# A change to a kernel

A Trainium2 kernel in Tile for eight cores. Each change is traced through the code before it is run; then its result is given, and at the end why.

## The inputs

From the reference program:

~~~python
D_MODEL = 1024
BATCH = 1
SEQ = 512
DEPTH = 1
CHUNK = 64
N_MEM = 256
A_HEADS = 8
A_HEAD_DIM = 64
A_WIDTH = A_HEADS * A_HEAD_DIM
DECAY_LORA = 64
AAA_LORA = 64
GATE_LORA = 128
LNX_EPS = 64e-5
B_BLOCKS = 8
B_WIDTH = 512
B_BLOCK_DIM = B_WIDTH // B_BLOCKS
B_CONV = 4
LRU_C = 8.0
X_HEADS = 4
X_HEAD_DIM = D_MODEL // X_HEADS
D_FF = 2816
FFN_CONV = 3
NORM_EPS = 1e-6
RWKV_COLS = 3 * A_WIDTH + DECAY_LORA + AAA_LORA + GATE_LORA
P_IN = RWKV_COLS + 2 * B_WIDTH + 2 * D_MODEL
kernel_name = "hybrid_rwkv7_rglru_gated_block"
~~~

The reference program's inputs, by name, type and shape, before any split over the cores:

~~~text
x: bfloat16 [1, 512, 1024]
mem: bfloat16 [1, 256, 1024]
norm_mix_g: bfloat16 [1, 1024]
w_in: bfloat16 [1, 1024, 4864]
b_in: bfloat16 [1, 4864]
mu_shift: bfloat16 [1, 1792]
w0: bfloat16 [1, 512]
w_lora_up: bfloat16 [1, 64, 512]
a0: bfloat16 [1, 512]
a_lora_up: bfloat16 [1, 64, 512]
g_lora_up: bfloat16 [1, 128, 512]
k_k: bfloat16 [1, 512]
k_a: bfloat16 [1, 512]
r_k: bfloat16 [1, 8, 64]
lnx_g: bfloat16 [1, 512]
lnx_b: bfloat16 [1, 512]
w_branch_a: bfloat16 [1, 512, 1024]
conv_b_w: bfloat16 [1, 4, 512]
conv_b_b: bfloat16 [1, 512]
w_rg_a: bfloat16 [1, 8, 64, 64]
b_rg_a: bfloat16 [1, 512]
w_rg_x: bfloat16 [1, 8, 64, 64]
b_rg_x: bfloat16 [1, 512]
lru_lambda: bfloat16 [1, 512]
w_branch_b: bfloat16 [1, 512, 1024]
w_mix_out: bfloat16 [1, 1024, 1024]
norm_x_g: bfloat16 [1, 1024]
norm_mem_g: bfloat16 [1, 1024]
w_cq: bfloat16 [1, 1024, 1024]
w_ckv: bfloat16 [1, 1024, 2048]
w_co: bfloat16 [1, 1024, 1024]
norm_ffn_g: bfloat16 [1, 1024]
w_ffn_in: bfloat16 [1, 1024, 5632]
ffn_conv_w: bfloat16 [1, 3, 2816]
ffn_conv_b: bfloat16 [1, 2816]
w_ffn_out: bfloat16 [1, 2816, 1024]
norm_final_g: bfloat16 [1024]
~~~

## The kernel

This version passes the check below. Parts that the changes do not touch are left out, as marked.

~~~python
import math
import numpy as np
from concourse import bass, mybir
from concourse.kernels.custom_comms.mesh import (
    tile_mesh_allgather_device,
    tile_mesh_alltoall_device,
    tile_mesh_einops_device,
)
DBG = None
ALL = ("core_a", "core_b", "hbm")
HEAD = ("core_a", "core_b")
G8 = [list(range(8))]
AF = mybir.ActivationFunctionType
OP = mybir.AluOpType
AX = mybir.AxisListType
F16 = mybir.dt.float16
BF = mybir.dt.bfloat16
F32 = mybir.dt.float32
MULT, ADD, SUB, MAX = OP.mult, OP.add, OP.subtract, OP.max
# ... lines 20 to 56 left out
def kernel(tc, ins, outs):
    nc = tc.nc
    V, S, P, T = nc.vector, nc.scalar, nc.gpsimd, nc.tensor
    dbg = DBG or (lambda *a: None)
    I = {k: v[0] if len(v.shape) > 1 and v.shape[0] == 1 else v for k, v in ins.items()}
    with tc.sbuf_pool(name="sb", bufs=1) as sb, tc.psum_pool(name="ps", bufs=1) as pp, tc.manual_schedule(
        engines={T.engine, V.engine, S.engine}
    ):
        rings = {"rg1": 21, "rg2": 14, "rg3": 3, "rg4": 16}
        def mk(shape, dt, name, tag=None):
            return sb.tile(list(shape), dt, name=name, tag=tag or name, bufs=rings.get(tag, 1))
        def bank(name, dt=F32, shape=None, tag="p", bufs=7):
            if shape is None:
                shape = [128, 512 if dt == F32 else 1024]
            return pp.tile(list(shape), dt, name=name, tag=tag, bufs=bufs)
        SYNC = mybir.DependencyInfo(mybir.DependencyClass.Sync, mybir.DependencyReason.DATA)
        def after(inst, dep):
# ... lines 74 to 94 stand in the diff
        def load_wh(a):
            c0 = (0, 512, 1024, 1792, 2304)[a]
# ... lines 97 to 104 stand in the diff
        )
        bl = mk([1, 256], BF, "bl")
# ... lines 107 to 110 left out
        for i, nme in enumerate(["w0", "a0", "k_k", "k_a", "r_k", "lru_lambda"]):
            src = I[nme] if nme == "r_k" else ins[nme]
            (nc.gpsimd if i < 2 else nc.scalar).dma_start(out=prmA[3 + i : 4 + i, :], in_=src[:, :])
        idb = mk([128, 128], BF, "idb")
        V.tensor_copy(idb[:], id16)
        pairm = mk([128, 128], F32, "pairm")
        V.tensor_tensor(
# ... lines 118 to 120 left out
            op=ADD,
        )
        mhalf = mk([128, 4], F32, "mhalf")
# ... lines 124 to 134 stand in the diff
        def token_rstd(ssq, name):
            tp = bank(name + "_tp")
            T.matmul(tp[:, 0:1], pairm[:], ssq[:], start=True, stop=True)
# ... lines 138 to 140 left out
            token_rstd.last = P.tensor_tensor(rs[:], ms[:], mhalf[:, 0:1], op=OP.pow)
            return rs
        junk = mk([128, 512], F32, "junk")
# ... lines 144 to 154 stand in the diff
            tpx[:, 0:512].rearrange("p (c h t) -> p h c t", c=4, h=2),
            bc(gmix.rearrange("p (h c) -> p h c", h=2).unsqueeze(3), [128, 2, 4, 64]),
# ... lines 157 to 175 stand in the diff
        gup = mk([128, 64], BF, "gup")
# ... lines 177 to 188 stand in the diff
            n = 4 if nme == "conv_b_w" else 1
            src = I[nme] if nme == "conv_b_w" else ins[nme]
            q_pool(prmA2[row : row + n, :], src[:, :])
# ... lines 192 to 198 stand in the diff
        q_pool(prmB[30:32, :], ins["ffn_conv_b"][0, 0:256].rearrange("(k p) -> k p", p=128))
        q_pool(prmB[32:35, 0:96], I["ffn_conv_w"][:, 256:352])
        q_pool(prmB[35:36, 0:96], ins["ffn_conv_b"][:, 256:352])
        gfin = mk([128, 512], BF, "gfin")
# ... lines 203 to 219 stand in the diff
                q_sync(
                    wbr[h * 64 : h * 64 + 64, q * 4 : q * 4 + 4],
                    I[nme][q * 256 : q * 256 + 256, :].rearrange("(r p) n -> p r n", p=64),
                )
        wmx = mk([128, 8, 1024], BF, "wmx")
# ... lines 225 to 228 left out
        wco = mk([128, 8, 1024], BF, "wco")
        for q in range(4):
            q_sync(wco[:, q * 2 : q * 2 + 2], I["w_co"][q * 256 : q * 256 + 256, :].rearrange("(k p) n -> p k n", p=128))
        wf, wfo = [], []
        def load_ffn(dep):
            hist.clear()
            hist.extend([dep, dep])
            wf.append(mk([128, 8, 704], BF, "wf", "wkv"))
            for a in range(2):
                q_sync(
                    wf[0][:, :, a * 352 : a * 352 + 352],
                    I["w_ffn_in"][:, bass.ds(pid * 352 + a * 2816, 352)].rearrange("(k p) n -> p k n", p=128),
                )
            wfo.append(mk([128, 3, 1024], BF, "wfo", "wh"))
            q_sync(wfo[0][:, 0:2], I["w_ffn_out"][0:256, :].rearrange("(k p) n -> p k n", p=128))
            q_sync(wfo[0][0:96, 2], I["w_ffn_out"][256:352, :])
# ... lines 245 to 264 left out
        PA = mk([128, 18], F32, "PA")
        col = lambda q: PA[:, q : q + 1]
        (MU_R, MU_K, MU_V, W0, A0, KK, KA, RK, LAM, CW0, CW1, CW2, CW3, CB, BGA, BGX, LG, LB) = range(18)
# ... lines 268 to 275 left out
        V.tensor_tensor(pm(14), pm(13), col(LAM), op=OP.min)
# ... lines 277 to 280 left out
        V.tensor_scalar(pm(15), pm(15), 1.0, None, op0=ADD)
# ... lines 282 to 286 left out
        V.tensor_scalar(pm(17), col(LAM), 0.0, None, op0=OP.min)
# ... lines 288 to 291 left out
        def params2():
            pa2_ps = bank("pa2_ps")
            for h in range(2):
                T.matmul(pa2_ps[h * 64 : h * 64 + 64, 0:9], prmA2[:, :], idb[0:9, 0:9], start=True, stop=True)
# ... lines 296 to 302 stand in the diff
            V.tensor_copy(PB[:], pb_ps[:, 0:38])
        xT = mk([128, 8, 64], BF, "xT")
        def residual():
# ... lines 306 to 311 left out
        def proj_full(name, w, brow, halves=1):
# ... lines 313 to 318 left out
        proj_full.ps = {}
# ... lines 320 to 353 left out
        HV = (slice(0, 64), slice(64, 128))
        gC = mk([128, 256], F16, "gC")
# ... lines 356 to 361 stand in the diff
        kq = mix_a("kT", 1, kps)
        lo1b = mk([128, 512], F16, "lo1b", "rg2")
        S.activation(lo1b[0:64, :], lo1[0:64, :], AF.Tanh)
# ... lines 365 to 389 left out
        L = mk([128, 256], F32, "L", "rg1")
        V.tensor_tensor_scan(L[:], scanm[:], lw[:], 0.0, MULT, ADD)
        eP = mk([128, 4, 64], F32, "eP")
# ... lines 393 to 398 stand in the diff
        V.tensor_scalar(ssm[:], ss_ps[:, 0:256], 1e-24, None, op0=MAX)
# ... lines 400 to 415 left out
        V.scalar_tensor_tensor(ar[:, :, 1:64], k3[:, :, 1:64], pm(10), eP[:, :, 0:63], op0=MULT, op1=MULT)
# ... lines 417 to 425 stand in the diff
        xb_ps = bank("xb_ps")
# ... lines 427 to 429 left out
        S.activation(xb16[:], xb_ps[:, 0:256], AF.Identity, bias=col(CB))
        psq = mk([128, 256], F32, "psq", "rg1")
# ... lines 432 to 440 stand in the diff
        kh16 = mk([128, 4, 64], F16, "kh16", "rg4")
        pend = bc(eP[:, :, 63:64], [128, 4, 64])
        P.tensor_tensor(bh16[:], bt[:], pend, op=MULT)
        P.tensor_tensor(kh16[:], kt[:], pend, op=MULT)
        vT = mix_b("vT", 2, vps, vq, F16)
        dg = mk([128, 4, 64], F32, "dg")
        P.tensor_tensor(dg[:], bc(pairm[:, 0:64].unsqueeze(1), [128, 4, 64]), pend, op=MULT)
# ... lines 448 to 465 stand in the diff
                for k in ks:
# ... lines 467 to 518 stand in the diff
            b = bank("G_ps%d" % q)
            ps = v3(b[:, :])
            for kk in range(4):
                k = q * 4 + kk
                for m in range(2):
# ... lines 524 to 532 stand in the diff
            lo2b = new("lo2b", "rg2", F16, 512)
            S.activation(lo2b[:], R["lo2"][:], AF.Tanh, scale=0.5)
            P.tensor_scalar(lo2b[:], lo2b[:], 0.5, 0.5, op0=MULT, op1=ADD)
        def w_g():
            g_ps = bank("g_ps")
# ... lines 538 to 547 stand in the diff
                T.matmul(ps[:, q * 256 : q * 256 + 256], wrg[:, q, :], xb16[:], start=True, stop=True)
            S.activation(new("tga")[:], ps[:, 0:256], AF.Tanh, bias=pm(11), scale=0.5)
            S.activation(new("tgx")[:], ps[:, 256:512], AF.Tanh, bias=pm(12), scale=0.5)
# ... lines 551 to 561 left out
        def w_py():
            tpy, gpy = new("tpy"), new("gpy")
# ... lines 564 to 566 left out
        def w_ln():
            m2_ = R["m2_"]
            S.preload_act_table_set("natural_log_exp_and_others")
            S.activation(m2_[:], m2_[:], AF.Ln)
# ... lines 571 to 624 stand in the diff
                for f in w:
# ... lines 626 to 628 left out
        def fill(n=1):
            for _ in range(n):
                next(bgw, None)
        def mm8(ps, lhs, rhs, start=True, stop=True):
            for c in range(4):
                for p in HV:
                    T.matmul(ps[p, c, :], lhs(p, c), rhs(p, c), start=start and (stop or c == 0), stop=stop, skip_group_check=True)
        sub = lambda t, q=slice(0, 64): (lambda p, c: t[p, c, q])
        allq = slice(None)
        mrep = lambda m: bc(m.unsqueeze(1), [128, 4, 64])
# ... lines 639 to 645 stand in the diff
            P.tensor_tensor(o[:], raw[:], mrep(mUpi), op=MULT)
        m1 = v3(bank("m1")[:, :])
        mm8(m1, sub(bt), sub(ar, allq))
# ... lines 649 to 654 left out
        def prod(name, lhs, rhs, eng, add=None, n=64):
            b = bank(name + "_ps")
            ps = v3(b[:, 0 : 4 * n], n)
            if add is not None:
                T.matmul(b[:, 0 : 4 * n], id16, f2(add), start=True, stop=False, skip_group_check=True)
            mm8(ps, sub(lhs), sub(rhs, allq), start=add is None)
            o = half(name) if n == 64 else mk([128, 4, n], F16, name, "rg2")
# ... lines 662 to 670 stand in the diff
        mm8(m2, sub(kt), sub(ar, allq))
        X0 = half("X0")
        V.tensor_tensor(X0[:], DT[:], mrep(i2[:]), op=ADD)
# ... lines 674 to 688 left out
        Vt = mk([128, 4, 64], F16, "Vt")
        BK = mk([128, 2, 4, 64], F16, "BK")
        Bh, Kh = BK[:, 0], BK[:, 1]
        RHS = mk([128, 4, 128], F16, "RHS", "rg2")
# ... lines 693 to 699 left out
        S.copy(BK[:].rearrange("p q c t -> p (q c t)"), tk_ps[:, 512:1024])
        fill()
        X3 = prod("X3", D8, X2, vc, add=X2)
# ... lines 703 to 712 stand in the diff
        T.matmul(r3b[:, :], id16, f2(R2), start=True, stop=False, skip_group_check=True)
# ... lines 714 to 720 stand in the diff
        MT = half("MT")
        V.tensor_tensor(MT[:], mt_ps, dg[:], op=ADD)
        z2_ps = v3(bank("z2_ps")[:, 0:256], 64)
        mm8(z2_ps, sub(Kh), sub(Vt), stop=False)
# ... lines 725 to 740 stand in the diff
                T.matmul(st[p, 0:64], MT[p, c, :], Sb[p, c, :], start=True, stop=True)
            V.tensor_tensor(Sb[:, c + 1, :], st[:, 0:64], Z[:, c, :], op=ADD)
            if c == 1:
# ... lines 744 to 750 stand in the diff
                T.matmul(u1[hi, 0:64], M0[hi, 0, :], MT[hi, 1, :], start=True, stop=True)
                T.matmul(u1[hi, 64:128], MT[hi, 1, :], M0[hi, 0, :], start=True, stop=True)
                V.tensor_copy(U[hi, 2, :], u1[hi, 0:64])
                V.tensor_copy(M0[hi, 1, :], u1[hi, 64:128])
                fill(1)
# ... lines 756 to 800 stand in the diff
            last = V.tensor_tensor(
                yAB[0:64, h * 4 : h * 4 + 4, :].rearrange("p c t -> p (c t)"), yg[HV[h], :], gC[HV[h], :], op=ADD
            )
# ... lines 804 to 813 stand in the diff
        x1 = f3(x1b[:, :])
        T.matmul(x1b[:, :], idb[:], xT[:].rearrange("p k t -> p (k t)"), start=True, stop=False, skip_group_check=True)
        mg = mk([128, 8, 64], F16, "mg")
        for q in range(2):
            ps = [bank("br%d%d" % (a, q))[:, 0:256].rearrange("p (m t) -> p m t", m=4) for a in range(2)]
            for m in range(4):
                for r in range(8):
                    for a, p in enumerate(HV):
                        T.matmul(
# ... lines 823 to 827 left out
                            skip_group_check=True,
# ... lines 829 to 842 stand in the diff
        sc_b = bank("sc_ps")
# ... lines 844 to 855 left out
        rs1 = mk([128, 1], F32, "rs1")
        P.tensor_tensor(rs1[:], ms1[:], mhalf[:, 0:1], op=OP.pow)
        sc3 = sc_b[:, :].rearrange("p (a m) -> p a m", a=2)
        mx = mk([128, 2], F32, "mx")
        nb = mk([128, 2], F32, "nb")
        pr = mk([128, 2, 256], F16, "pr", "rg2")
        sm = mk([128, 2], F32, "sm")
# ... lines 863 to 871 stand in the diff
            V.tensor_scalar(pr[:, a, :], pr[:, a, :], sm[:, a : a + 1], None, op0=MULT)
# ... lines 873 to 875 left out
            (V.tensor_copy if a else S.copy)(pT[:, 2 * a : 2 * a + 2].rearrange("p j h t -> p (j h t)"), pt_ps[:, 0:256])
        for a in range(2):
            for hd_ in (a, a + 2):
# ... lines 879 to 885 stand in the diff
                            stop=(r % 2 == 1),
# ... lines 887 to 900 stand in the diff
        for k in range(8):
            T.matmul(ss2[:, 0:64], onesb[:], sq2[:, k, :], start=(k == 0), stop=(k == 7))
        r2 = mk([128, 64], F32, "r2")
        S.activation(r2[:], ss2[:, 0:64], AF.Ln, bias=epsn[:], scale=1.0 / 1024)
        S.activation(r2[:], r2[:], AF.Exp, scale=-0.5)
        h2 = mk([128, 8, 64], F16, "h2", "rg2")
        h2T = mk([128, 2, 4, 512], F16, "h2T", "hT")
# ... lines 908 to 918 stand in the diff
            h = k // 4
            T.matmul(
                x3b[h * 64 : h * 64 + 64, (k % 4) * 128 : (k % 4) * 128 + 128], x2s[:, k, :], id32[:], start=(k % 4 == 0), stop=False, skip_group_check=True
            )
        cols = [(0, 128), (128, 128), (256, 96)]
        def ffn_mm(ps, off, i, q):
            c0, n = cols[i]
# ... lines 926 to 935 left out
        for i, (c0, n) in enumerate(cols):
# ... lines 937 to 945 left out
        for i, (c0, n) in enumerate(cols):
# ... lines 947 to 949 left out
# ... lines 950 to 993 stand in the diff
~~~

## The check

Each version is built for the chip and then run in the instruction-level simulator with its race detector on. The run must end, and the outputs must be finite and agree with the reference within bounds. A version can fail by a data race, a semaphore race, a deadlock, NaN or inf, wrong values, a read of memory that it has not written, or a refusal by the build. The simulator fills memory that was never written with NaN and refuses most reads of bytes that still belong to an earlier tile. Tile gives a tile its slot at its first write; tiles of one tag take their slots in the order in which the code first writes them, while other ready work may be reordered; a deadlock over slots is found when the kernel is built.

## Change 1, to the kernel above

~~~diff
--- before.py
+++ after.py
@@ -74,21 +74,30 @@
             tc.add_manual_dep(inst.ins, dep.ins.name, SYNC, reason="load order")
         win = I["w_in"]
         bin_ = ins["b_in"]
-        S.preload_act_table_set("exp_and_others")
         xo = mk([128, 512], BF, "xo")
         for h in range(2):
-            nc.sync.dma_start(out=xo[h * 64 : h * 64 + 64, :], in_=I["x"][:, h * 512 : h * 512 + 512])
+            (nc.scalar if h else nc.sync).dma_start(out=xo[h * 64 : h * 64 + 64, :], in_=I["x"][:, h * 512 : h * 512 + 512])
+        S.preload_act_table_set("exp_and_others")
         hn = const_table()
         ch = mk([128, hn.shape[1]], F16, "ch")
-        prmB1 = mk([10, 128], BF, "prmB1")
+        prmB1 = mk([18, 128], BF, "prmB1")
         nc.sync.dma_start(out=ch[:], in_=nc.inline_tensor(hn, name="ctab_h")[:, :])
-        nc.scalar.dma_start(out=prmB1[0:8, :], in_=ins["norm_mix_g"][0, :].rearrange("(k p) -> k p", p=128))
-        nc.scalar.dma_start(out=prmB1[8:10, :], in_=ins["mu_shift"][0, 1536:1792].rearrange("(k p) -> k p", p=128))
+        nc.gpsimd.dma_start(out=prmB1[0:8, :], in_=ins["norm_mix_g"][0, :].rearrange("(k p) -> k p", p=128))
+        nc.gpsimd.dma_start(out=prmB1[8:10, :], in_=ins["mu_shift"][0, 1536:1792].rearrange("(k p) -> k p", p=128))
+        nc.gpsimd.dma_start(out=prmB1[10:18, :], in_=ins["norm_mem_g"][0, :].rearrange("(k p) -> k p", p=128))
+        memt = mk([128, 1024], BF, "memt")
+        nc.sync.dma_start(out=memt[:], in_=I["mem"][:, :])
         id16 = ch[:, 0:128]
         mD, mE, mDT, mUp, mUpi = (ch[:, 128 + 64 * q : 192 + 64 * q] for q in range(5))
+        pid = nc.sync.partition_id()
+        wkv = mk([128, 2, 8, 256], BF, "wkv")
+        hd = nc.s_assert_within(pid >> 1, 0, 3, skip_runtime_bounds_check_because="the core index is below 8")
+        load_kv = lambda a: nc.sync.dma_start(
+            out=wkv[:, a], in_=I["w_ckv"][:, bass.ds(hd * 256 + a * 1024, 256)].rearrange("(k p) n -> p k n", p=128)
+        )
+        load_kv(0)
         wl = mk([128, 8, 256], BF, "wl")
         nc.sync.dma_start(out=wl[:], in_=win[:, 1536:1792].rearrange("(k p) n -> p k n", p=128))
-        pid = nc.sync.partition_id()
         wh = mk([128, 5, 8, 64], BF, "wh")
         bh = mk([1, 5, 64], BF, "bh")
         prmA = mk([9, 64], BF, "prmA")
@@ -97,8 +106,6 @@
             return nc.sync.dma_start(
                 out=wh[:, a], in_=win[:, bass.ds(pid * 64 + c0, 64)].rearrange("(k p) n -> p k n", p=128)
             )
-        load_wh(1)
-        load_wh(0)
         nc.sync.dma_start(out=bh[:, 0:3, :], in_=bin_[:, 0:1536].rearrange("o (a n) -> o a n", a=3)[:, :, bass.ds(pid * 64, 64)])
         nc.sync.dma_start(
             out=prmA[0:3, :], in_=ins["mu_shift"][0, 0:1536].rearrange("(a n) -> a n", a=3)[:, bass.ds(pid * 64, 64)]
@@ -124,11 +131,6 @@
         V.memset(mhalf[:], -0.5)
         hT = mk([128, 8, 515], F16, "hT")
         V.memset(hT[:, :, 0:3], 0.0)
-        pb1_ps = bank("pb1_ps")
-        T.matmul(pb1_ps[:, 0:10], prmB1[:, :], idb[0:10, 0:10], start=True, stop=True)
-        PB1 = mk([128, 10], F32, "PB1")
-        V.tensor_copy(PB1[:], pb1_ps[:, 0:10])
-        gmix = PB1[:, 0:8]
         v3 = lambda ap, n=128: ap.rearrange("p (c t) -> p c t", c=4)
         def bc(ap, shape):
             return ap.broadcast_to(list(shape))
@@ -144,11 +146,30 @@
         ssx = mk([128, 1], F32, "ssx")
         S.activation(junk[:], xo[:], AF.Square, accum_out=ssx[:])
         rsx = token_rstd(ssx, "nx")
+        ssm_ = mk([128, 1], F32, "ssm_")
+        jk2 = mk([128, 1024], BF, "jk2", "junk")
+        S.activation(jk2[:], memt[:], AF.Square, accum_out=ssm_[:])
+        V.tensor_scalar(ssm_[:], ssm_[:], 1.0 / 1024, 1e-6, op0=MULT, op1=ADD)
+        rsm = mk([128, 1], F32, "rsm")
+        P.tensor_tensor(rsm[:], ssm_[:], mhalf[:, 0:1], op=OP.pow)
+        pb1_ps = bank("pb1_ps")
+        T.matmul(pb1_ps[:, 0:18], prmB1[:, :], idb[0:18, 0:18], start=True, stop=True)
+        PB1 = mk([128, 18], F32, "PB1")
+        V.tensor_copy(PB1[:], pb1_ps[:, 0:18])
+        gmem = PB1[:, 10:18]
+        gmix = PB1[:, 0:8]
         xn = mk([128, 512], F16, "xn", "rg2")
         V.tensor_scalar(xn[:], xo[:], rsx[:], None, op0=MULT)
         tpx = bank("tpx", F16)
         for c in range(4):
             T.transpose(tpx[:, c * 128 : c * 128 + 128], xn[:, c * 128 : c * 128 + 128], id16)
+        mn = mk([128, 1024], F16, "mn", "Gc")
+        mT = mk([128, 8, 128], F16, "mT")
+        mT_ps = bank("mT_ps", F16)
+        for q in range(2):
+            V.tensor_scalar(mn[:, q * 512 : q * 512 + 512], memt[:, q * 512 : q * 512 + 512], rsm[:], None, op0=MULT)
+            for k in range(q * 4, q * 4 + 4):
+                T.transpose(mT_ps[:, k * 128 : k * 128 + 128], mn[:, k * 128 : k * 128 + 128], id16)
         ho = mk([128, 8, 64], F16, "ho", "rg2")
         ho_i = V.tensor_tensor(
             ho[:].rearrange("p (h c) t -> p h c t", h=2),
@@ -157,19 +178,25 @@
             op=MULT,
         )
         tile_mesh_einops_device(tc, hT[:, :, 3:515], ho[:], repeat="R p k t -> S p k (R t)", replica_groups=G8)
+        V.tensor_tensor(
+            mT[:, 0:4], mT_ps[:, 0:512].rearrange("p (k t) -> p k t", k=4), bc(gmem[:, 0:4].unsqueeze(2), [128, 4, 128]), op=MULT
+        )
+        for k in range(4, 8):
+            S.activation(mT[:, k, :], mT_ps[:, k * 128 : k * 128 + 128], AF.Copy, scale=gmem[:, k : k + 1])
         hist = []
         def q_sync(out, in_):
             i = nc.sync.dma_start(out=out, in_=in_)
             after(i, hist[-2] if len(hist) > 1 else ho_i)
             hist.append(i)
-        def q_act(out, in_):
-            after(nc.scalar.dma_start(out=out, in_=in_), ho_i)
         def q_pool(out, in_):
             after(nc.gpsimd.dma_start(out=out, in_=in_), ho_i)
         pow_i = token_rstd.last
         def late_pool(fn):
             with tc.issue_after(pow_i.ins):
                 fn()
+        for a in (1, 0):
+            after(load_wh(a), ho_i)
+        after(load_kv(1), ho_i)
         for a in (2, 3, 4):
             after(load_wh(a), ho_i)
         after(nc.sync.dma_start(out=bh[:, 3:5, :], in_=bin_[:, 1792:2816].rearrange("o (a n) -> o a n", a=2)[:, :, bass.ds(pid * 64, 64)]), ho_i)
@@ -177,12 +204,8 @@
         gbias = lambda: nc.sync.dma_start(
             out=prmB[36:38, :], in_=bin_[:, 2816:4864].rearrange("o (a n) -> (o a) n", a=2)[:, bass.ds(pid * 128, 128)]
         )
-        q_act(gup[:], I["g_lora_up"][:, :])
         wrg = mk([128, 2, 128], BF, "wrg")
         late_pool(lambda: P.memset(wrg[:], 0.0))
-        for q, nme in enumerate(("w_rg_a", "w_rg_x")):
-            for h in range(2):
-                q_act(wrg[h * 64 : h * 64 + 64, q, h * 64 : h * 64 + 64], ins[nme][0, 0, :, :])
         prmA2 = mk([9, 64], BF, "prmA2")
         row = 0
         for nme in ["conv_b_w", "conv_b_b", "b_rg_a", "b_rg_x", "lnx_g", "lnx_b"]:
@@ -192,7 +215,7 @@
             row += n
         prmB = mk([38, 128], BF, "prmB")
         late_pool(lambda: P.memset(prmB[:], 0.0))
-        for q, nme in enumerate(("norm_mem_g", "norm_x_g", "norm_ffn_g")):
+        for q, nme in ((1, "norm_x_g"), (2, "norm_ffn_g")):
             q_pool(prmB[q * 8 : q * 8 + 8, :], ins[nme][0, :].rearrange("(k p) -> k p", p=128))
         for j in range(3):
             q_pool(prmB[24 + 2 * j : 26 + 2 * j, :], I["ffn_conv_w"][j, 0:256].rearrange("(k p) -> k p", p=128))
@@ -203,17 +226,17 @@
         for h in range(2):
             q_pool(gfin[h * 64 : h * 64 + 64, :], ins["norm_final_g"][h * 512 : h * 512 + 512].partition_broadcast(64))
         after(gbias(), ho_i)
-        memt = mk([128, 1024], BF, "memt")
-        q_sync(memt[:], I["mem"][:, :])
-        wkv = mk([128, 2, 8, 256], BF, "wkv")
-        hd = nc.s_assert_within(pid >> 1, 0, 3, skip_runtime_bounds_check_because="the core index is below 8")
-        for a in range(2):
-            q_sync(wkv[:, a], I["w_ckv"][:, bass.ds(hd * 256 + a * 1024, 256)].rearrange("(k p) n -> p k n", p=128))
         wcq = mk([128, 8, 256], BF, "wcq")
         q_sync(wcq[:], I["w_cq"].rearrange("(k p) n -> p k n", p=128))
         wg = mk([128, 2, 8, 128], BF, "wg")
         for a in range(2):
             q_sync(wg[:, a], win[:, bass.ds(pid * 128 + 2816 + a * 1024, 128)].rearrange("(k p) n -> p k n", p=128))
+        after(nc.sync.dma_start(out=gup[:], in_=I["g_lora_up"][:, :]), ho_i)
+        for q, nme in enumerate(("w_rg_a", "w_rg_x")):
+            for h in range(2):
+                after(
+                    nc.sync.dma_start(out=wrg[h * 64 : h * 64 + 64, q, h * 64 : h * 64 + 64], in_=ins[nme][0, 0, :, :]), ho_i
+                )
         wbr = mk([128, 8, 1024], BF, "wbr")
         for q in range(2):
             for h, nme in enumerate(("w_branch_a", "w_branch_b")):
@@ -296,7 +319,7 @@
             V.tensor_copy(PA[:, 9:18], pa2_ps[:, 0:9])
             V.tensor_scalar(PM[:, 11:13], PA[:, BGA : BGA + 2], 0.5, None, op0=MULT)
         PB = mk([128, 38], F32, "PB")
-        gmem, gx, gffn = (PB[:, 8 * q : 8 * q + 8] for q in range(3))
+        gx, gffn = (PB[:, 8 * q : 8 * q + 8] for q in (1, 2))
         def params_b():
             pb_ps = bank("pb_ps")
             T.matmul(pb_ps[:, 0:38], prmB[:, :], idb[0:38, 0:38], start=True, stop=True)
@@ -356,6 +379,13 @@
         gL = mk([128, 256], F16, "gL")
         yAB = mk([128, 8, 64], F16, "yAB")
         rAB = mk([128, 8, 64], F16, "rAB")
+        kv = mk([128, 512], F16, "kv")
+        def w_kv(a):
+            ps = bank("kv_ps%d" % a)[:, 0:256]
+            for k in range(8):
+                T.matmul(ps, mT[:, k, :], wkv[:, a, k, :], start=(k == 0), stop=(k == 7))
+            S.activation(kv[:, a * 256 : a * 256 + 256], ps, AF.Copy, scale=1.0 if a else 1.0 / 16)
+        w_kv(0)
         lora("lo1", 0)
         kps = proj_t2("kT_ps", 1, 1)
         lo1 = lora_mix("lo1", 0)
@@ -393,6 +423,7 @@
         eN = mk([128, 4, 64], F32, "eN")
         S.activation(f2(eN), L[:], AF.Exp, scale=-1.0)
         S.activation(f2(eP), L[:], AF.Exp)
+        w_kv(1)
         px = proj_t2("px_ps", 3, 3)
         rT = mix_b("rT", 0, rps, rq, F32)
         ssm = mk([128, 256], F32, "ssm", "rg1")
@@ -417,9 +448,6 @@
         bt = mk([128, 4, 64], F32, "bt")
         V.tensor_tensor(f2(bt), q1[:], rss[:], op=MULT)
         vq = mix_a("vT", 2, vps)
-        ssm_ = mk([128, 1], F32, "ssm_")
-        jk2 = mk([128, 1024], BF, "jk2", "junk")
-        S.activation(jk2[:], memt[:], AF.Square, accum_out=ssm_[:])
         pxc = mk([128, 259], F16, "pxc", "rg2")
         S.copy(pxc[:], px[:, 0:259])
         py = proj_t2("py_ps", 4, 0)
@@ -432,9 +460,27 @@
         pyc = mk([128, 256], F32, "pyc", "rg1")
         S.activation(psq[:], py[:, 0:256], AF.Square)
         S.copy(pyc[:], py[:, 0:256])
+        R = {}
+        def w_kvT():
+            ps = bank("kvT_ps", F16)
+            for j in range(2):
+                T.transpose(ps[:, j * 128 : j * 128 + 128], kv[:, j * 128 : j * 128 + 128], id16)
+            R["kvT"] = mk([128, 2, 128], F16, "kvT")
+            S.copy(R["kvT"][:].rearrange("p c t -> p (c t)"), ps[:, 0:256])
+        def w_wq(m):
+            if m == 0:
+                R["wqT"] = mk([128, 2, 1024], BF, "wqT", "wkv")
+            ps = bank("wq_ps%d" % m, BF)
+            for k in range(8):
+                T.transpose(ps[:, k * 128 : k * 128 + 128], wcq[:, k, m * 128 : m * 128 + 128], idb[:])
+            S.copy(R["wqT"][:, m, 0:512], ps[:, 0:512])
+            S.copy(R["wqT"][:, m, 512:1024], ps[:, 512:1024])
+        w_kvT()
+        for m in range(2):
+            w_wq(m)
         params_b()
         bgh = mk([128, 2], F32, "bgh")
-        V.tensor_scalar(bgh[:], PB[:, 36:38], 0.5, None, op0=MULT)
+        V.tensor_scalar(bgh[:], PB[:, 36:38], -1.0, None, op0=MULT)
         at16 = mk([128, 4, 64], F16, "at16", "rg4")
         P.tensor_copy(at16[:], ar[:, :, 0:64])
         bh16 = mk([128, 4, 64], F16, "bh16", "rg4")
@@ -448,18 +494,14 @@
         rk = mk([128, 256], F16, "rk", "rg2")
         P.tensor_scalar(k2[:], k2[:], col(RK), None, op0=MULT)
         P.tensor_tensor(rk[:], rT[:], k2[:], op=MULT)
-        P.tensor_scalar(ssm_[:], ssm_[:], 1.0 / 1024, 1e-6, op0=MULT, op1=ADD)
-        rsm = mk([128, 1], F32, "rsm")
-        P.tensor_tensor(rsm[:], ssm_[:], mhalf[:, 0:1], op=OP.pow)
         gt = mk([128, 8, 2, 64], F16, "gt")
         sg = mk([128, 8, 2, 64], F16, "sg")
         Gall = mk([128, 8, 1024], F16, "Gall")
         Vall = mk([128, 8, 256], F16, "Vall")
-        R = {}
         def new(name, tag="rg1", dt=F32, n=256):
             R[name] = mk([128, n], dt, name, tag)
             return R[name]
-        def full_parts(name, w, brow):
+        def full_parts(name, w, brow, split=((0, 1, 2), (3, 4, 5), (6, 7))):
             def part(ks):
                 if ks[0] == 0:
                     R[name] = bank(name)
@@ -467,52 +509,7 @@
                     T.matmul(R[name][:, :], w(k), hT[:, k, 3:515], start=(k == 0), stop=(k == 7 and brow is None))
                 if ks[-1] == 7 and brow is not None:
                     T.matmul(R[name][:, :], brow, onesr[:, 3:515], start=False, stop=True)
-            return [lambda: part((0, 1, 2)), lambda: part((3, 4, 5)), lambda: part((6, 7))]
-        def w_mn():
-            R["mn"] = mk([128, 1024], F16, "mn", "Gc")
-            V.tensor_scalar(R["mn"][:], memt[:], rsm[:], None, op0=MULT)
-        def w_mT():
-            R["mT_ps"] = bank("mT_ps", F16)
-            R["mT"] = mk([128, 8, 128], F16, "mT")
-            for k in range(8):
-                T.transpose(R["mT_ps"][:, k * 128 : k * 128 + 128], R["mn"][:, k * 128 : k * 128 + 128], id16)
-            w_mTe(0)
-        def w_mTe(q):
-            V.tensor_tensor(
-                R["mT"][:, q * 4 : q * 4 + 4],
-                R["mT_ps"][:, q * 512 : q * 512 + 512].rearrange("p (k t) -> p k t", k=4),
-                bc(gmem[:, q * 4 : q * 4 + 4].unsqueeze(2), [128, 4, 128]),
-                op=MULT,
-            )
-        def w_kv(q):
-            if q == 0:
-                R["kv_ps"] = bank("kv_ps")
-            for k in range(q * 4, q * 4 + 4):
-                T.matmul(
-                    R["kv_ps"][:, :].rearrange("p (a n) -> p a n", a=2), R["mT"][:, k, :], wkv[:, :, k, :], start=(k == 0), stop=(k == 7)
-                )
-            if q:
-                kv = mk([128, 512], F16, "kv")
-                R["kv"] = kv
-                S.activation(kv[:, 0:256], R["kv_ps"][:, 0:256], AF.Copy, scale=1.0 / 16)
-                V.tensor_copy(kv[:, 256:512], R["kv_ps"][:, 256:512])
-                tile_mesh_einops_device(
-                    tc, Vall[:], kv[:, 256:512], repeat="R p f -> S p R f", replica_groups=G8, stream="bg"
-                )
-        def w_kvT():
-            ps = bank("kvT_ps", F16)
-            for j in range(2):
-                T.transpose(ps[:, j * 128 : j * 128 + 128], R["kv"][:, j * 128 : j * 128 + 128], id16)
-            R["kvT"] = mk([128, 2, 128], F16, "kvT")
-            S.copy(R["kvT"][:].rearrange("p c t -> p (c t)"), ps[:, 0:256])
-        def w_wq(m):
-            if m == 0:
-                R["wqT"] = mk([128, 2, 1024], BF, "wqT", "wl")
-            ps = bank("wq_ps%d" % m, BF)
-            for k in range(8):
-                T.transpose(ps[:, k * 128 : k * 128 + 128], wcq[:, k, m * 128 : m * 128 + 128], idb[:])
-            S.copy(R["wqT"][:, m, 0:512], ps[:, 0:512])
-            V.tensor_copy(R["wqT"][:, m, 512:1024], ps[:, 512:1024])
+            return [lambda ks=ks: part(ks) for ks in split]
         def w_G(q):
             if q == 0:
                 R["Gc"] = mk([128, 8, 128], F16, "Gc")
@@ -524,9 +521,17 @@
                     T.matmul(
                         ps[:, kk, :], R["wqT"][:, m, k * 128 : k * 128 + 128], R["kvT"][:, m, :], start=(m == 0), stop=(m == 1), skip_group_check=True
                     )
-            R["Gi"] = V.tensor_tensor(
-                R["Gc"][:, q * 4 : q * 4 + 4, :], ps, bc(gx[:, q * 4 : q * 4 + 4].unsqueeze(2), [128, 4, 128]), op=MULT
-            )
+            if q == 0:
+                V.tensor_tensor(R["Gc"][:, 0:4, :], ps, bc(gx[:, 0:4].unsqueeze(2), [128, 4, 128]), op=MULT)
+            else:
+                for k in range(4, 8):
+                    S.activation(R["Gc"][:, k, :], ps[:, k - 4, :], AF.Copy, scale=gx[:, k : k + 1])
+                tile_mesh_einops_device(
+                    tc, Vall[:], kv[:, 256:512], repeat="R p f -> S p R f", replica_groups=G8, stream="bg"
+                )
+                tile_mesh_einops_device(
+                    tc, Gall[:], R["Gc"][:], repeat="R p k m -> S p k (R m)", replica_groups=G8, stream="bg"
+                )
         def w_lo2():
             R["lo2"] = lora_mix("lo2", 1)
         def w_lo2b():
@@ -538,10 +543,13 @@
             for h in range(2):
                 T.matmul(g_ps[h * 64 : h * 64 + 64, 0:256], gup[:, :], R["lo2b"][:, h * 256 : h * 256 + 256], start=True, stop=True)
             T.matmul(g_ps[:, 256:512], onesh[:], rk[:], start=True, stop=True, skip_group_check=True)
-            S.activation(gL[:], g_ps[:, 0:256], AF.Copy, scale=col(LG))
+            gg = mk([128, 512], F32, "gg", "rg3")
+            S.copy(gg[:], g_ps[:, :])
+            S.activation(gL[:], gg[:, 0:256], AF.Copy, scale=col(LG))
             bv = new("bv")
-            V.tensor_tensor(bv[:], g_ps[:, 256:512], vT[:], op=MULT)
-            V.scalar_tensor_tensor(gC[:], bv[:], col(LB), g_ps[:, 0:256], op0=ADD, op1=MULT)
+            P.tensor_tensor(bv[:], gg[:, 256:512], vT[:], op=MULT)
+            P.tensor_scalar(bv[:], bv[:], col(LB), None, op0=ADD)
+            P.tensor_tensor(gC[:], bv[:], gg[:, 0:256], op=MULT)
         def w_rg():
             ps = bank("rg_ps")
             for q in range(2):
@@ -571,54 +579,53 @@
             S.activation(m2_[:], m2_[:], AF.Exp, scale=0.5)
             P.memset(m2_[0:64, 0:1], 1.0)
             P.tensor_tensor(R["u"][:], R["u"][:], m2_[:], op=MULT)
+        def w_yB(h):
+            P.tensor_tensor(
+                yAB[64:128, h * 4 : h * 4 + 4, :].rearrange("p c t -> p (c t)"), R["hh"][HV[h], :], R["gpy"][HV[h], :], op=MULT
+            )
         def w_h0():
             hh, av, u = new("hh"), R["av"], R["u"]
             R["hin"] = mk([128, 1], F32, "hin")
             V.tensor_tensor_scan(hh[0:64, :], av[0:64, :], u[0:64, :], 0.0, MULT, ADD)
             V.tensor_copy(R["hin"][64:128, :], hh[0:64, 255:256])
+            w_yB(0)
         def w_h1():
             hh, av, u = R["hh"], R["av"], R["u"]
             V.tensor_tensor_scan(hh[64:128, :], av[64:128, :], u[64:128, :], R["hin"][64:128, :], MULT, ADD)
-            for h in range(2):
-                P.tensor_tensor(
-                    yAB[64:128, h * 4 : h * 4 + 4, :].rearrange("p c t -> p (c t)"), hh[HV[h], :], R["gpy"][HV[h], :], op=MULT
-                )
+            w_yB(1)
         def w_gate(a):
-            gtmp = new("gtmp%d" % a, "rg2", F16, 512)
-            S.activation(gtmp[:], R["gate%d" % a][:, :], AF.Tanh, bias=bgh[:, a : a + 1], scale=0.5)
-            P.tensor_scalar(
-                gt[:, :, a, :], gtmp[:].rearrange("p (s t) -> p s t", s=8), 0.5, 0.5, op0=MULT, op1=ADD
-            )
+            e = mk([128, 512], F32, "gtmp%d" % a, "rg3")
+            S.activation(e[:], R["gate%d" % a][:, :], AF.Exp, bias=bgh[:, a : a + 1], scale=-1.0)
+            S.activation(e[:], e[:], AF.Ln, bias=1.0)
+            S.activation(gt[:, :, a, :], e[:].rearrange("p (s t) -> p s t", s=8), AF.Exp, scale=-1.0)
             if a == 1:
                 tile_mesh_alltoall_device(
-                    tc, sg[:].rearrange("p r a t -> p r (a t)"), gt[:].rearrange("p r a t -> p r (a t)"), replica_groups=G8
+                    tc, sg[:].rearrange("p r a t -> p r (a t)"), gt[:].rearrange("p r a t -> p r (a t)"), replica_groups=G8, stream="bg"
                 )
         P.tensor_scalar(psq[:], psq[:], 0.044715, 1.0, op0=MULT, op1=ADD)
         P.tensor_tensor(psq[:], pyc[:], psq[:], op=MULT)
         onesh = mk([128, 128], F16, "onesh")
         late_pool(lambda: P.tensor_copy(onesh[:], ones_bd[:]))
         lo2p = full_parts("lo2_ps", lambda k: wl[:, k, 128:256], bl[:, 128:256])
-        ga = [full_parts("gate%d" % a, lambda k, a=a: wg[:, a, k, :], None) for a in range(2)]
+        ga = [full_parts("gate%d" % a, lambda k, a=a: wg[:, a, k, :], None, ((0, 1), (2, 3), (4, 5), (6, 7))) for a in range(2)]
         L_ = lambda f, *a: (lambda: f(*a))
         work = [
             [w_rg],
             [lo2p[0]],
             [lo2p[1], w_la],
             [lo2p[2], lambda: proj_full.ps.update(lo2_ps=R["lo2_ps"]), w_py],
-            [w_lo2, ga[0][0]],
-            [w_lo2b, ga[0][1]],
-            [ga[0][2], ga[1][0]],
-            [L_(w_gate, 0), ga[1][1]],
+            [w_lo2, L_(w_G, 0)],
+            [w_lo2b, L_(w_G, 1)],
+            [w_ln, ga[0][0], ga[0][1]],
+            [ga[0][2]],
+            [ga[0][3], w_g],
+            [L_(w_gate, 0), ga[1][0]],
+            [ga[1][1]],
             [ga[1][2]],
-            [L_(w_gate, 1), w_g],
-            [w_ln, w_mn],
-            [w_mT],
-            [w_h0, L_(w_mTe, 1), L_(w_kv, 0)],
-            [L_(w_kv, 1)],
-            [w_h1, w_kvT, L_(w_wq, 0)],
-            [L_(w_wq, 1)],
-            [L_(w_G, 0)],
-            [L_(w_G, 1), residual],
+            [ga[1][3], L_(w_gate, 1)],
+            [w_h0],
+            [w_h1],
+            [residual],
         ]
         def steps():
             for w in work:
@@ -639,7 +646,7 @@
         half = lambda name: mk([128, 4, 64], F16, name, "rg4")
         DT, D, E, AkT, RbT, RkT = (mk([128, 4, 64], F16, n) for n in ("DT", "D", "E", "AkT", "RbT", "RkT"))
         i2 = mk([128, 64], F16, "i2")
-        P.tensor_copy(i2[:], pairm[:, 0:64])
+        late_pool(lambda: P.tensor_copy(i2[:], pairm[:, 0:64]))
         def read_mask(o, m, name):
             raw = mk([128, 4, 64], F32, name, "rg1")
             S.copy(raw[:], m[:, :, 64:128])
@@ -662,9 +669,6 @@
             eng(f2(o), b[:, 0 : 4 * n])
             return o
         vc, sc = V.tensor_copy, S.copy
-        def both_eng(o, i):
-            S.copy(o[:, 0:256], i[:, 0:256])
-            V.tensor_copy(o[:, 256:512], i[:, 256:512])
         D2 = prod("D2", DT, D, vc)
         D2T = prod("D2T", D, DT, sc)
         m2 = v3(bank("m2")[:, :])
@@ -703,10 +707,10 @@
         fill()
         F_ = prod("F_", X3, E, vc)
         FT = prod("FT", E, X3, sc)
-        R1 = prod("R1", X3, RHS, both_eng, n=128)
+        R1 = prod("R1", X3, RHS, sc, n=128)
         fill()
         F2T = prod("F2T", F_, FT, sc)
-        R2 = prod("R2", FT, R1, both_eng, add=R1, n=128)
+        R2 = prod("R2", FT, R1, vc, add=R1, n=128)
         fill()
         r3b = bank("R3_ps")
         r3 = v3(r3b[:, :])
@@ -714,7 +718,7 @@
         mm8(r3, sub(F2T), sub(R2, allq), start=False)
         W1, W2 = half("W1"), half("W2")
         V.tensor_copy(W1[:], r3[:, :, 0:64])
-        S.copy(W2[:], r3[:, :, 64:128])
+        V.tensor_copy(W2[:], r3[:, :, 64:128])
         fill()
         mt_ps = v3(bank("mt_ps")[:, 0:256], 64)
         mm8(mt_ps, sub(W1), sub(Bh))
@@ -725,16 +729,15 @@
         mm8(z2_ps, sub(Bh), sub(W2), start=False)
         Z = mk([128, 4, 64], F32, "Z")
         S.copy(Z[:], z2_ps)
-        fill(1)
         rt_ps = v3(bank("rt_ps")[:, 0:256], 64)
         mm8(rt_ps, sub(W1), sub(RbT))
+        fill()
         Sb = mk([128, 4, 64], F16, "Sb")
         V.tensor_copy(Sb[:, 1, :], Z[:, 0, :])
         RT = half("RT")
         lo_, hi = HV
         U = mk([128, 4, 64], F16, "U")
         M0 = mk([128, 2, 64], F16, "M0")
-        fill(1)
         for c in range(1, 3):
             st = bank("st%d" % c)
             for p in HV:
@@ -744,7 +747,7 @@
                 V.tensor_tensor(RT[:], rt_ps, ar[:, :, 64:128], op=ADD)
                 u0 = bank("u0")
                 T.matmul(u0[hi, 0:64], MT[hi, 0, :], id16[hi, hi], start=True, stop=True)
-                S.copy(M0[hi, 0, :], u0[hi, 0:64])
+                V.tensor_copy(M0[hi, 0, :], u0[hi, 0:64])
                 fill()
             else:
                 u1 = bank("u1")
@@ -756,45 +759,49 @@
         st = bank("st3")
         T.matmul(st[hi, 0:64], MT[lo_, 3, :], Sb[lo_, 3, :], start=True, stop=True)
         V.tensor_tensor(Sb[hi, 0, :], st[hi, 0:64], Z[lo_, 3, :], op=ADD)
+        fill()
         u2 = bank("u2")
         T.matmul(u2[hi, 0:64], M0[hi, 1, :], MT[hi, 2, :], start=True, stop=True)
         V.tensor_copy(U[hi, 3, :], u2[hi, 0:64])
-        y_ps = v3(bank("y_ps")[:, 0:256], 64)
-        mm8(y_ps, sub(RkT), sub(Vt), stop=False)
-        mm8(y_ps, sub(RbT), sub(W2), start=False, stop=False)
+        y_b = [bank("y_ps%d" % q)[:, 0:128].rearrange("p (c t) -> p c t", c=2) for q in range(2)]
+        ysl = lambda p, c: y_b[c // 2][p, c % 2, :]
+        for first, L, Rr in ((True, RkT, Vt), (False, RbT, W2)):
+            for c in range(4):
+                for p in HV:
+                    T.matmul(ysl(p, c), L[p, c, :], Rr[p, c, :], start=first and c % 2 == 0, stop=False, skip_group_check=True)
         cs = v3(bank("cs")[:, 0:256], 64)
         for c, w in ((1, MT[hi, 0, :]), (2, U[hi, 2, :]), (3, U[hi, 3, :])):
             T.matmul(cs[hi, c, :], w, Sb[hi, 0, :], start=True, stop=True, skip_group_check=True)
         for c in range(1, 4):
-            T.matmul(y_ps[lo_, c, :], RT[lo_, c, :], Sb[lo_, c, :], start=False, stop=True, skip_group_check=True)
-        T.matmul(y_ps[hi, 0, :], RT[hi, 0, :], Sb[hi, 0, :], start=False, stop=True, skip_group_check=True)
+            T.matmul(ysl(lo_, c), RT[lo_, c, :], Sb[lo_, c, :], start=False, stop=True, skip_group_check=True)
+        T.matmul(ysl(hi, 0), RT[hi, 0, :], Sb[hi, 0, :], start=False, stop=True, skip_group_check=True)
+        fill()
         V.tensor_tensor(Sb[hi, 1:4, :], cs[hi, 1:4, :], Sb[hi, 1:4, :], op=ADD)
+        fill()
         for c in range(1, 4):
-            T.matmul(y_ps[hi, c, :], RT[hi, c, :], Sb[hi, c, :], start=False, stop=True, skip_group_check=True)
+            T.matmul(ysl(hi, c), RT[hi, c, :], Sb[hi, c, :], start=False, stop=True, skip_group_check=True)
         bs = mk([128, 4, 6], F32, "bs")
         mv = mk([128, 4, 2], F32, "mv")
         for c in range(4):
-            V.bn_stats(bs[:, c, :], y_ps[:, c, :])
-        fill()
+            V.bn_stats(bs[:, c, :], ysl(slice(0, 128), c))
         for c in range(4):
             V.bn_aggr(mv[:, c, :], bs[:, c, :])
-        fill()
         rstd = mk([128, 4], F32, "rstd")
         nmr = mk([128, 4], F32, "nmr")
         S.activation(rstd[:], mv[:, :, 1], AF.Ln, bias=epsl[:])
         S.activation(rstd[:], rstd[:], AF.Exp, scale=-0.5)
+        fill()
         V.scalar_tensor_tensor(nmr[:], mv[:, :, 0], -1.0, rstd[:], op0=MULT, op1=MULT)
-        yn = half("yn")
+        yn, yn2 = half("yn"), half("yn2")
         for c in range(2):
-            V.tensor_scalar(yn[:, c, :], y_ps[:, c, :], mv[:, c, 0:1], rstd[:, c : c + 1], op0=SUB, op1=MULT)
+            V.tensor_scalar(yn[:, c, :], ysl(slice(0, 128), c), mv[:, c, 0:1], rstd[:, c : c + 1], op0=SUB, op1=MULT)
         for c in range(2, 4):
-            S.activation(yn[:, c, :], y_ps[:, c, :], AF.Identity, bias=nmr[:, c : c + 1], scale=rstd[:, c : c + 1])
-        fill()
+            S.activation(yn2[:, c, :], ysl(slice(0, 128), c), AF.Identity, bias=nmr[:, c : c + 1], scale=rstd[:, c : c + 1])
         yt = bank("yt")
         yt3 = v3(yt[:, 0:256], 64)
         for c in range(4):
             for p in HV:
-                T.matmul(yt3[p, c, :], yn[p, c, :], id16[p, p], start=True, stop=True, skip_group_check=True)
+                T.matmul(yt3[p, c, :], (yn if c < 2 else yn2)[p, c, :], id16[p, p], start=True, stop=True, skip_group_check=True)
         yg = mk([128, 256], F16, "yg", "rg2")
         V.tensor_tensor(yg[:], yt[:, 0:256], gL[:], op=MULT)
         for h in range(2):
@@ -804,10 +811,6 @@
         tile_mesh_alltoall_device(tc, rAB[:], yAB[:], replica_groups=G8)
         for _ in bgw:
             pass
-        g_last = tile_mesh_einops_device(
-            tc, Gall[:], R["Gc"][:], repeat="R p k m -> S p k (R m)", replica_groups=G8, stream="bg"
-        )
-        load_ffn(R["Gi"])
         dbg("yAB", yAB[:])
         f3 = lambda ap: ap.rearrange("p (m t) -> p m t", m=8)
         x1b = bank("x1", tag="x1", bufs=1)
@@ -829,14 +832,15 @@
                         )
             o = [mk([128, 4, 64], F16, "o%d%d" % (a, q), "rg4") for a in range(2)]
             for a in range(2):
-                V.tensor_tensor(o[a][:], ps[a], sg[:, q * 4 : q * 4 + 4, a, :], op=MULT)
+                oi = V.tensor_tensor(o[a][:], ps[a], sg[:, q * 4 : q * 4 + 4, a, :], op=MULT)
             V.tensor_tensor(mg[:, q * 4 : q * 4 + 4], o[0][:], o[1][:], op=ADD)
+            if q == 0:
+                load_ffn(oi)
         for k in range(8):
             for m in range(8):
                 T.matmul(x1[:, m, :], wmx[:, k, m * 128 : m * 128 + 128], mg[:, k, :], start=False, stop=False, skip_group_check=True)
         x16 = mk([128, 8, 64], F16, "x16", "rg2")
-        V.tensor_copy(x16[:, 0:4].rearrange("p k t -> p (k t)"), x1b[:, 0:256])
-        S.copy(x16[:, 4:8].rearrange("p k t -> p (k t)"), x1b[:, 256:512])
+        S.copy(x16[:].rearrange("p k t -> p (k t)"), x1b[:, :])
         sq1 = mk([128, 8, 64], BF, "sq1", "rg2")
         S.activation(sq1[:].rearrange("p k t -> p (k t)"), x1b[:, :], AF.Square)
         dbg("x1", x16[:])
@@ -863,9 +867,10 @@
         pT = mk([128, 4, 2, 64], F16, "pT", "rg2")
         for a in range(2):
             V.reduce_max(mx[:, a : a + 1], sc3[:, a, :], axis=AX.X)
-            V.tensor_scalar(nb[:, a : a + 1], mx[:, a : a + 1], rs1[:], -1.0, op0=MULT, op1=MULT)
+        V.tensor_scalar(nb[:], mx[:], rs1[:], -1.0, op0=MULT, op1=MULT)
+        for a in range(2):
             S.activation(pr[:, a, :], sc3[:, a, :], AF.Exp, bias=nb[:, a : a + 1], scale=rs1[:], accum_out=sm[:, a : a + 1])
-        o_ps = f3(bank("o_ps")[:, :])
+        o_ps = [f3(bank("o_ps%d" % a)[:, :]) for a in range(2)]
         oT = mk([128, 8, 64], F16, "oT", "rg2")
         for a in range(2):
             V.reciprocal(sm[:, a : a + 1], sm[:, a : a + 1])
@@ -879,7 +884,7 @@
                 for j in range(2):
                     for r in (2 * hd_, 2 * hd_ + 1):
                         T.matmul(
-                            o_ps[:, 2 * hd_ + j, :],
+                            o_ps[a][:, 2 * hd_ + j, :],
                             Vall[:, r, j * 128 : j * 128 + 128],
                             pT[:, r % 4, r // 4, :],
                             start=(r % 2 == 0),
@@ -887,14 +892,15 @@
                             skip_group_check=True,
                         )
             v4 = lambda t: t.rearrange("p (hh a j) t -> p hh a j t", hh=2, a=2)[:, :, a]
-            (V.tensor_copy if a else S.copy)(v4(oT[:]), v4(o_ps))
+            (V.tensor_copy if a else S.copy)(v4(oT[:]), v4(o_ps[a]))
         for k in (0, 1, 4, 5, 2, 3, 6, 7):
             for m in range(8):
                 T.matmul(
                     x1[:, m, :], wco[:, k, m * 128 : m * 128 + 128], oT[:, k, :], start=False, stop=(k == 7), skip_group_check=True
                 )
         sq2 = mk([128, 8, 64], BF, "sq2", "rg2")
-        S.activation(sq2[:].rearrange("p k t -> p (k t)"), x1b[:, :], AF.Square)
+        S.activation(sq2[:, 0:4].rearrange("p k t -> p (k t)"), x1b[:, 0:256], AF.Square)
+        S.activation(sq2[:, 4:8].rearrange("p k t -> p (k t)"), x1b[:, 256:512], AF.Square)
         x2g = mk([128, 8, 64], F32, "x2g", "rg3")
         V.tensor_tensor(x2g[:], x1, bc(gffn.unsqueeze(2), [128, 8, 64]), op=MULT)
         ss2 = bank("ss2")
@@ -908,11 +914,11 @@
         for q in range(2):
             V.tensor_tensor(h2[:, q * 4 : q * 4 + 4], x2g[:, q * 4 : q * 4 + 4], bc(r2[:].unsqueeze(1), [128, 4, 64]), op=MULT)
             tile_mesh_einops_device(
-                tc, h2T[:, q], h2[:, q * 4 : q * 4 + 4], repeat="R p k t -> S p k (R t)", replica_groups=G8
+                tc, h2T[:, q], h2[:, q * 4 : q * 4 + 4], repeat="R p k t -> S p k (R t)", replica_groups=G8, stream=("bg" if q else None)
             )
-        S.preload_act_table_set("gelu_apprx_tanh_and_others")
         x2s = mk([128, 8, 64], F32, "x2s", "rg3")
         S.copy(x2s[:].rearrange("p k t -> p (k t)"), x1b[:, :])
+        S.preload_act_table_set("gelu_apprx_tanh_and_others")
         dbg("x2", x2s[:])
         x3b = bank("x3", tag="x1", bufs=1)
         for k in range(8):
@@ -950,44 +956,49 @@
             o = mk([128, 512], BF, "act%d" % i, "rg2")
             V.tensor_tensor(o[0:n, :], fv[i][0:n, :], gl[i][0:n, :], op=MULT)
             act.append(o)
-        snd = mk([128, 2, 8, 256], BF, "snd", "wbr")
-        both = mk([128, 2, 2, 8, 256], BF, "both", "Gall")
-        for q in range(2):
+        pieces = ((0, 256, None), (256, 128, "bg"), (384, 128, "bg2"))
+        ss3 = mk([128, 3], F32, "ss3")
+        junk2 = mk([128, 512], F32, "junk2", "junk")
+        got = []
+        for q, (c0, n, stm) in enumerate(pieces):
+            snd = mk([128, 8, n], BF, "snd%d" % q, ("wbr", "wmx", "wg")[q])
+            rcv = mk([128, 8, n], BF, "rcv%d" % q, ("Gall", "wcq", "mT")[q])
             for s in range(8):
                 ps = bank("fo%d%d" % (q, s))
-                for i, (c0, n) in enumerate(cols):
+                for i, (_, rows) in enumerate(cols):
                     for h in range(2):
                         T.matmul(
-                            ps[h * 64 : h * 64 + 64, 0:256],
-                            act[i][0:n, s * 64 : s * 64 + 64],
-                            wfo[0][0:n, i, h * 512 + q * 256 : h * 512 + q * 256 + 256],
+                            ps[h * 64 : h * 64 + 64, 0:n],
+                            act[i][0:rows, s * 64 : s * 64 + 64],
+                            wfo[0][0:rows, i, h * 512 + c0 : h * 512 + c0 + n],
                             start=(i == 0),
                             stop=(i == 2),
                         )
-                (S.copy if s % 2 else V.tensor_copy)(snd[:, q, s, :], ps[:, 0:256])
-            tile_mesh_alltoall_device(tc, both[:, 0, q], snd[:, q], replica_groups=G8)
-        ss3 = mk([128, 2], F32, "ss3")
-        junk2 = mk([128, 512], F32, "junk2", "junk")
+                (S.copy if s % 2 else V.tensor_copy)(snd[:, s, :], ps[:, 0:n])
+            tile_mesh_alltoall_device(tc, rcv[:], snd[:], replica_groups=G8, stream=stm)
+            got.append(rcv)
         tp = bank("nf_tp")
-        for q in range(2):
-            cs_ = slice(q * 256, q * 256 + 256)
+        for q, (c0, n, _) in enumerate(pieces):
             for r in range(8):
-                T.matmul(x3b[:, cs_], idb[:], both[:, 0, q, r, :], start=False, stop=(r == 7), skip_group_check=True)
-            S.activation(junk2[:, cs_], x3b[:, cs_], AF.Square, accum_out=ss3[:, q : q + 1])
-        for q in range(2):
-            T.matmul(tp[:, 0:1], pairm[:], ss3[:, q : q + 1], start=(q == 0), stop=(q == 1))
+                T.matmul(x3b[:, c0 : c0 + n], idb[:], got[q][:, r, :], start=False, stop=(r == 7), skip_group_check=True)
+            S.activation(junk2[:, c0 : c0 + n], x3b[:, c0 : c0 + n], AF.Square, accum_out=ss3[:, q : q + 1])
+        for q in range(3):
+            T.matmul(tp[:, 0:1], pairm[:], ss3[:, q : q + 1], start=(q == 0), stop=(q == 2))
         ms = mk([128, 1], F32, "nf_ms")
         V.tensor_scalar(ms[:], tp[:, 0:1], 1.0 / 1024, 1e-6, op0=MULT, op1=ADD)
         rs3 = mk([128, 1], F32, "nf_rs")
         P.tensor_tensor(rs3[:], ms[:], mhalf[:, 0:1], op=OP.pow)
         fo = mk([128, 2, 256], BF, "fo")
         o3 = outs[0][0].rearrange("(r t) c -> t r c", t=64)
+        fin = mk([128, 2, 8, 256], BF, "fin", "wco")
         for q in range(2):
             cs_ = slice(q * 256, q * 256 + 256)
             V.scalar_tensor_tensor(fo[:, q], x3b[:, cs_], rs3[:], gfin[:, cs_], op0=MULT, op1=MULT)
-            tile_mesh_allgather_device(tc, both[:, 1, q], fo[:, q], "R p f -> S p R f", replica_groups=G8)
+            tile_mesh_allgather_device(
+                tc, fin[:, q], fo[:, q], "R p f -> S p R f", replica_groups=G8, stream=("bg" if q else None)
+            )
         for q in range(2):
             for h in range(2):
                 (nc.sync if h else nc.scalar).dma_start(
-                    out=o3[:, :, h * 512 + q * 256 : h * 512 + q * 256 + 256], in_=both[h * 64 : h * 64 + 64, 1, q]
+                    out=o3[:, :, h * 512 + q * 256 : h * 512 + q * 256 + 256], in_=fin[h * 64 : h * 64 + 64, q]
                 )
~~~

### Trace

1. The diff in order.
 - Loads: `xo` is split over two queues, `prmB1` grows to 18 rows, and `memt` and `wkv[:,0]` load early. `load_wh(1)`, `load_wh(0)`, `gup` and `wrg` now wait on `ho_i`.
 - Memory norm: `ssm_`, `rsm`, `mn` (tag "Gc"), `mT` and `mT_ps` move ahead of `ho`.
 - `w_kv(0)` and `w_kv(1)`, `w_kvT` and `w_wq` move inline. `wqT` takes tag "wkv" instead of "wl".
 - `w_G` splits between V and S and issues the Vall and Gall collectives. `w_g` goes through `gg` (rg3). `w_gate` becomes Exp/Ln/Exp. The work list is reordered, with 16 entries.
 - Chain: fills move, `y_ps` becomes two banks, `yn2` is added. `load_ffn` moves into the branch loop and `o_ps` becomes two banks.
 - Tail: three pieces with tags wbr/wmx/wg and Gall/wcq/mT, streams "bg" and "bg2", `fin` on "wco".

2. Early loads. Does anything ahead of `ho_i` need a load that waits on `ho_i`? V reaches `ho_i` after `PB1` (from `prmB1`, `idb`), `xn` (from `xo`, `rsx`) and `mn` (from `memt`, `rsm`). Those loads carry no `after(..., ho_i)`. `rsm` reads `mhalf`, set earlier. `pid` is now defined before `load_kv`, and `ho_i` exists before the `after` calls. No cycle appears.

3. `PB1`: ten plus eight rows make 18; `prmB1[10:18]` is loaded from `norm_mem_g`; the matmul uses `idb[0:18, 0:18]` and writes 18 columns; `gmem = PB1[:, 10:18]`. `PB` rows 0:8 now hold the `P.memset(prmB[:], 0.0)` zeros, and `gx, gffn` still take 8:16 and 16:24. All bytes have writers.

4. `mT_ps` is 1024 F16, 2048 bytes, one bank. PE writes slots 0 to 3 after the first half of `mn`, then 4 to 7. V then reads 0:512 and S reads 512:1024 of that same bank. Is that a PSUM collision? The Trainium skill's PSUM page says reads by two engines of one bank and quadrant collide. Tile orders same-bank pairs of two engines within a tensor, so these are serialised. The same holds for `x1b`, where V's `x2g` and S's `sq2` share one tile.

5. Tag "wkv" with one slot: `wkv` 2·8·256·2 = 8192 bytes, `wqT` 4096, `wf` 8·704·2 = 11264. First writes come as `load_kv(0)`, then `w_wq(0)`, then `load_ffn`. The last `wkv` read is `w_kv(1)`, placed before `px`, and `w_wq(0)` follows. The last `wqT` read is `w_G(1)`, work entry 6, and `load_ffn(oi)` follows the drain of `bgw`. PE order agrees with slot order, so no slot cycle.

6. Tag "Gc": `mn` 2048 bytes, read by eight transposes, then `Gc` 2048 bytes at entry 5. Tag "junk": `junk`, `jk2`, `junk2`, each 2048 bytes. Both close.

7. Work order against consumers. `w_g` (entry 9) needs `lo2b` (entry 6), `gup`, `rk`, `vT`: present. `w_gate` needs `bgh` after `params_b()`. Tanh work sits in entries 1, 3, 4 and 6, and `w_ln` with its preload is entry 7; later background work uses Ln, Exp and Copy. The gate is exp(-ln(1+exp(-z))) with `bgh` = -bias, the sigmoid, as 0.5·tanh(z/2)+0.5 was.

8. Does `yAB` get its lower half before the all-to-all, which precedes `for _ in bgw`? `w_h1` is entry 15 in both lists. Printed fills before the collective: old are BK, X3, R1, R2, W, two after Z, c==1, c==2, two at bn, one after `yn`: 12. New are BK, X3, R1, R2, W, `rt`, c==1, c==2, `st3`, RT matmuls, `Sb`, `rstd`: 12. The generator body and some fills are left out, but the count and index are unchanged, so entry 15 is reached where it was. `w_yB(0)` reads `hh[0:64]` after the first scan; `w_yB(1)` follows the second.

9. PSUM ring of 7. Taking three hidden fills, `gate1` opens at c==1 and ends after `cs`: `st2, u1, st3, u2, y_ps0, y_ps1, cs` are seven later tiles. Would `cs` wait on `gate1`, whose last matmuls come later on PE? Only if slots rotated blindly. Slots are taken from a free pool; `st2`, `u1`, `st3` and `u2` are released by V adds and copies that do not need `cs`. Live at once are `gate1`, two y banks and `cs`. No cycle follows.

10. `y_b`: start is set for c = 0 and c = 2 on each half, the first write in each bank and half. c = 1 finds cleared bits and overwrites. The later RbT and RT terms add. The skill's PSUM page ties the clear to bank and quadrants, and the halves are disjoint quadrants. V normalises c 0,1 from bank 0 into `yn`; S handles c 2,3 from bank 1 into `yn2`; the transposes choose by `c < 2`, so unwritten parts are never read.

11. `o_ps[a]` holds columns 4·hh + 2a + j; `v4` picks exactly those. Each pair starts and ends before the next start, so a bit clear costs nothing. `w_g`: P reads `gg` in SBUF, never PSUM, which is legal for that engine.

12. Tail: pieces 0:256, 256:384, 384:512 cover 512. `snd` sizes 4096, 2048, 2048 fit wbr, wmx, wg; `rcv` fits Gall, wcq (4096), mT (2048); `fin` 8192 fits wco. Those earlier tiles were last read before. `ss3` has three columns, all summed. `(_, rows)` keeps `n` and `c0` intact for the piece. `fin` is written by both gathers before the output DMAs.

13. Streams: "bg" carries Vall, Gall, `sg`, the second `h2T` half, piece 1 and the last gather, in one program order on all cores. "bg2" is new; the helper's treatment of it is not printed, and the Trainium skill does not say. Removed names `both_eng`, `q_act`, `g_last` show no printed use left. Ln with `bias=1.0` is an immediate, allowed for an activation operand.

14. No step ends in a fault. The riskiest access is `wqT` on the "wkv" slot, closed by `w_kv(1)` standing before `w_wq(0)`. The residual doubt is the builder's handling of "bg2" and of slots around the split gates. The forecast is a pass.

Verdict before the run: it passes the check (chance of passing: 73 in 100).

### Result

The version passed the check.

## Why change 1 passed

A near version was refused by the build:

~~~text
   AssertionError: matmul output free dimension mismatch: expected 64 (rhs free dimension), but got 32
~~~

From that version to this one:

~~~diff
--- before.py
+++ after.py
@@ -764,5 +764,5 @@
         T.matmul(u2[hi, 0:64], M0[hi, 1, :], MT[hi, 2, :], start=True, stop=True)
         V.tensor_copy(U[hi, 3, :], u2[hi, 0:64])
-        y_b = [v3(bank("y_ps%d" % q)[:, 0:128], 64) for q in range(2)]
+        y_b = [bank("y_ps%d" % q)[:, 0:128].rearrange("p (c t) -> p c t", c=2) for q in range(2)]
         ysl = lambda p, c: y_b[c // 2][p, c % 2, :]
         for first, L, Rr in ((True, RkT, Vt), (False, RbT, W2)):
~~~

The split of the output accumulator is where the near version broke. The change puts four chunks into two banks, each viewed through 128 columns, two chunks per bank. `v3 = lambda ap, n=128: ap.rearrange("p (c t) -> p c t", c=4)` always cuts into four; its argument `n` does not enter the expression. The kernel's other printed `v3(..., 64)` calls work because they pass 256 columns, and 256 / 4 = 64.

The near version wrote `v3(bank("y_ps%d" % q)[:, 0:128], 64)`, so each chunk became 128 / 4 = 32 columns. The first product, `T.matmul(ysl(p, c), L[p, c, :], Rr[p, c, :], ...)`, streams `Vt[p, c, :]`, 64 wide, into it. That is the refusal's "expected 64 (rhs free dimension), but got 32"; the message names no line, but `y_b` is the only line that differs.

The passing line spells out `c=2`, giving 128 / 2 = 64, and `y_b[c // 2][p, c % 2, :]` then covers each bank's two chunks. The rule comes from the message: outside FP8 DoubleRow, an output's free width must equal the moving operand's. Start flags fit too: `c % 2 == 0` marks the first write in each bank and half.

On a chip. No chip run of this version is shown, and a pass in the simulator leaves that open.

The trace in hindsight. The forecast was right. Step 10 came closest: it settled start flags, quadrants and the `yn`/`yn2` choice, but never divided 128 by the chunk count, the one check the near version fails. Step 1 is false where it says "`gup` and `wrg` now wait on `ho_i`": the removed `q_act` already did `after(nc.scalar.dma_start(out=out, in_=in_), ho_i)`, so the wait is not new; the queue changed, to `nc.sync`, and the loads now stand after those of `wg`. Step 3 is false where it says "`PB` rows 0:8": the zeros stand in rows 0:8 of `prmB`, and the transposing matmul puts them in columns 0:8 of `PB`, as `gx` and `gffn` are columns 8:16 and 16:24. In step 8, "reached where it was" holds for the number of the fill and not for its place: the last printed fill moved from after `yn` to before `nmr`, still ahead of the all-to-all. Fills recount as 12 and 12, and `w_h1` is entry 15 in both lists. Steps 8 and 9 rest on the left-out generator body and a guess of three hidden fills; step 13 on an unprinted helper. The pass settles, for the checker, the doubts over "bg2" and the bank slots.

To carry over. When a PSUM tile is split into smaller banks and viewed through an existing reshape helper, expand the helper's fixed factors and check that columns divided by chunks equals the moving operand's width.
